# A change to a kernel

A Trainium2 kernel in Tile. Each change is traced through the code before it is run; then its result is given, and at the end why.

## The inputs

From the reference program:

~~~python
D_MODEL = 1024
BATCH = 1
SEQ = 1024
DEPTH = 1
DEC_BATCH = 8
DEC_SEQ = 1
PAST_LEN = 8192
PAGE_SIZE = 128
LRU_WIDTH = D_MODEL
LRU_BLOCKS = 16
LRU_BLOCK = LRU_WIDTH // LRU_BLOCKS
CONV_W = 4
LRU_C = 8.0
N_HEADS = 16
N_KV = 4
HEAD_DIM = D_MODEL // N_HEADS
GROUP = N_HEADS // N_KV
WINDOW = 128
Q_W = N_HEADS * HEAD_DIM
KV_W = N_KV * HEAD_DIM
N_MEM = 256
N_XHEADS = 4
XHEAD_DIM = D_MODEL // N_XHEADS
XW = N_XHEADS * XHEAD_DIM
N_BRANCH = 3
D_FF = -(-8 * D_MODEL // (3 * 256)) * 256
LN_EPS = 1e-5
ALPHA = (2 * DEPTH) ** 0.25
BETA = (8 * DEPTH) ** -0.25
COL_WIDTHS = (LRU_WIDTH, LRU_WIDTH, Q_W, KV_W, KV_W, XW, N_BRANCH * D_MODEL)
SPLIT_IDX = [int(c) for c in np.cumsum(COL_WIDTHS)[:-1]]
IN_COLS = int(sum(COL_WIDTHS))
kernel_name = "hybrid_rglru_swa_memxattn_decode_step"
_drawn_inputs = setup_inputs
def setup_inputs(seed: int = 0) -> dict:
    key = jax.random.key(seed)
    ks = iter(jax.random.split(key, 40))
    nrm = lambda shape, s=1.0: jax.random.normal(next(ks), shape, jnp.float32) * s
    L = DEPTH
    a_init = jax.random.uniform(next(ks), (L, LRU_WIDTH), jnp.float32, 0.9, 0.999)
    return {
        "x_prompt": nrm((BATCH, SEQ, D_MODEL)),
        "x_sample": nrm((DEC_BATCH, DEC_SEQ, D_MODEL)),
        "state_conv": nrm((L, DEC_BATCH, CONV_W - 1, LRU_WIDTH)),
        "state_h": nrm((L, DEC_BATCH, LRU_WIDTH)),
        "cache_win_k": nrm((L, DEC_BATCH, WINDOW, N_KV, HEAD_DIM)),
        "cache_win_v": nrm((L, DEC_BATCH, WINDOW, N_KV, HEAD_DIM)),
        "cache_mem_k": nrm((L, DEC_BATCH, N_MEM, N_XHEADS, XHEAD_DIM)),
        "cache_mem_v": nrm((L, DEC_BATCH, N_MEM, N_XHEADS, XHEAD_DIM)),
        "mem_prompt": nrm((BATCH, N_MEM, D_MODEL)),
        "w_mem_kv": nrm((L, D_MODEL, 2 * XW), D_MODEL ** -0.5),
        "w_in": nrm((L, D_MODEL, IN_COLS), D_MODEL ** -0.5),
        "b_gates": nrm((L, N_BRANCH, D_MODEL), 0.02),
        "conv_w": nrm((L, CONV_W, LRU_WIDTH), CONV_W ** -0.5),
        "conv_b": nrm((L, LRU_WIDTH), 0.02),
        "lru_wa": nrm((L, LRU_BLOCKS, LRU_BLOCK, LRU_BLOCK), LRU_BLOCK ** -0.5),
        "lru_ba": nrm((L, LRU_WIDTH), 0.02),
        "lru_wx": nrm((L, LRU_BLOCKS, LRU_BLOCK, LRU_BLOCK), LRU_BLOCK ** -0.5),
        "lru_bx": nrm((L, LRU_WIDTH), 0.02),
        "lru_lambda": jnp.log(a_init) - jnp.log1p(-a_init),
        "sinks": nrm((L, N_HEADS), 0.5),
        "w_branch": nrm((L, N_BRANCH, D_MODEL, D_MODEL), D_MODEL ** -0.5),
        "w_out": nrm((L, D_MODEL, D_MODEL), BETA * D_MODEL ** -0.5),
        "ln1_g": 1.0 + nrm((L, D_MODEL), 0.02),
        "ln1_b": nrm((L, D_MODEL), 0.02),
        "w_gate_up": nrm((L, D_MODEL, 2 * D_FF), D_MODEL ** -0.5),
        "w_down": nrm((L, D_FF, D_MODEL), BETA * D_FF ** -0.5),
        "ln2_g": 1.0 + nrm((L, D_MODEL), 0.02),
        "ln2_b": nrm((L, D_MODEL), 0.02),
    }
def setup_inputs(seed=0):
    import zlib
    import numpy as np
    out = dict(_drawn_inputs(seed))
    spreads = {}
    factors = {'b_gates': 37.608,
     'lru_ba': 8.0,
     'lru_bx': 7.369,
     'sinks': 30.685,
     'ln1_g': 2.716,
     'ln1_b': 2.797,
     'ln2_g': 7.88,
     'ln2_b': 8.752}
    for name, (base, spread) in spreads.items():
        noise = np.random.default_rng([zlib.crc32(name.encode()), seed]).standard_normal(out[name].shape)
        drawn = base * np.exp(spread * noise) if base else spread * noise
        out[name] = __import__('jax').numpy.asarray(drawn.astype(out[name].dtype))
    for name, factor in factors.items():
        out[name] = (out[name] * factor).astype(out[name].dtype)
    return out
~~~

## The kernel

This version passes the check below. Parts that the changes do not touch are left out, as marked.

~~~python
import math
from contextlib import ExitStack
import concourse.bass as bass
import concourse.tile as tile
from concourse import mybir
F32 = mybir.dt.float32
F32R = mybir.dt.float32r
AF = mybir.ActivationFunctionType
ALU = mybir.AluOpType
AX = mybir.AxisListType
PSUM = bass.MemoryType.PSUM
DRAM = bass.MemoryType.DRAM
P = 128
D = 1024
KT = D // P
TP = 1024
NB = 8
T = TP + NB
CH = ((0, 384), (384, 384), (768, 264))
NM = 256
NF = 22
FPARTS = ((0, 8), (8, 7), (15, 7))
NORM_AT = (0, 3)
BANKS = {"mm": 3, "s": 2, "t": 2, "o": 1}
DEC_VALUES = ((), (), (), (0,1), (2,), (3,), (4, 5), (6, 7))
YR_AFTER = ((2,), (3,), (4,), (5,), (6,), (), (), (7,))
ALPHA = 2.0 ** 0.25
LN_EPS = 1e-5
NEG = -1.0e30
GELU_C = math.sqrt(2.0 / math.pi)
GELU_A = math.sqrt(0.044715)
V_BG, V_CW, V_CB, V_BA, V_BX, V_LAM = 0, 24, 56, 64, 72, 80
V_G1, V_B1, V_G2, V_B2, V_SNK, V_SNKD, V_EPS, V_N = 88, 96, 104, 112, 120, 136, 137, 138
class Builder:
    def __init__(self, ctx, tc, io):
        self.nc = tc.nc
        self.tc = tc
        self.io = io
        self.ctx = ctx
    def slot(self, kind, c, name, n=None):
        return self.slots.tile([P, n or CH[c][1]], F32R, tag=f"{kind}{c}", name=name)
    def bank(self, tag, name):
        return self.psum.tile([P, 512], F32, tag=tag, name=name, bufs=BANKS[tag])
    def split(self, hi, lo, src):
        ins = self.nc.scalar.copy(hi, src).ins
        self.nc.vector.tensor_sub(lo, src, hi.bitcast(F32))
        return ins
    def split_scaled(self, hi, lo, src, scale):
        nc = self.nc
        nc.scalar.mul(hi, src, scale)
        nc.vector.scalar_tensor_tensor(lo, src, scale, hi.bitcast(F32), op0=ALU.mult, op1=ALU.subtract)
    def raw(self, src, n, name):
        r = self.wpool.tile([P, D], F32, tag="wraw", name=name, bufs=self.wb[0])
        self.last_load = self.nc.sync.dma_start(r[:, :n], src).ins
        return r
    def weights(self, src, n, name):
        raw = self.raw(src, n, f"{name}_r")
        hi = self.wpool.tile([P, D], F32R, tag="whi", name=f"{name}_h", bufs=self.wb[1])
        lo = self.wpool.tile([P, D], F32R, tag="wlo", name=f"{name}_l", bufs=self.wb[2])
        self.last_split = self.split(hi[:, :n], lo[:, :n], raw[:, :n])
        return hi, lo
    def mm3(self, ps, terms):
        nc = self.nc
        last = len(terms) - 1
        for i, ((sh, sl), (mh, ml)) in enumerate(terms):
            nc.tensor.matmul(ps, sh, mh, start=i == 0, stop=False)
            nc.tensor.matmul(ps, sh, ml, start=False, stop=False)
            self.last_mm = nc.tensor.matmul(ps, sl, mh, start=False, stop=i == last).ins
    def mm_tile(self, w, act, c, name, tag="mm", nk=KT):
        n = CH[c][1]
        ps = self.bank(tag, name)
        self.mm3(ps[:, :n], [
            ((w[0][:, k * P:(k + 1) * P], w[1][:, k * P:(k + 1) * P]), act[k][c]) for k in range(nk)
        ])
        return ps[:, :n]
    def load_branch(self, src, name):
        nc = self.nc
        act = [[None] * 3 for _ in range(KT)]
        for c, (t0, n) in enumerate(CH):
            for k in range(KT):
                hi, lo = self.slot("H", c, f"{name}h{k}_{c}"), self.slot("L", c, f"{name}l{k}_{c}")
                nc.sync.dma_start(lo.bitcast(F32), src[:, k, t0:t0 + n])
                self.split(hi, lo, lo.bitcast(F32))
                act[k][c] = (hi, lo)
        return act
    def setup(self):
        nc, ctx, tc, io = self.nc, self.ctx, self.tc, self.io
        self.cst = ctx.enter_context(tc.tile_pool(name="cst", bufs=1))
        self.slots = ctx.enter_context(tc.tile_pool(name="slots", bufs=16))
        self.wpool = ctx.enter_context(tc.tile_pool(name="wpool", bufs=3))
        self.wb = (2, 3, 2)
        self.psum = ctx.enter_context(tc.tile_pool(name="psum", bufs=1, space=PSUM))
        self.dram = ctx.enter_context(tc.tile_pool(name="scr", bufs=1, space=DRAM))
        self.ident = self.cst.tile([P, P], F32, name="ident")
        self.mask = self.cst.tile([P, 256], F32, name="mask")
        self.ones = self.cst.tile([P, P], F32R, name="ones")
        self.vec = self.cst.tile([P, V_N], F32, name="vec")
        nc.vector.memset(self.ones.bitcast(F32), 1.0 / D)
    def load_consts(self):
        nc, io = self.nc, self.io
        nc.sync.dma_start(self.vec, io["vec"])
        nc.sync.dma_start(self.ident, io["cst"][:, 0:P])
        nc.sync.dma_start(self.mask, io["cst"][:, P:P + 256])
    def load_x(self, c):
        t0, n = CH[c]
        for k in range(0, KT, 2):
            raw = self.ph.tile([P, TP], F32, tag="cq", name=f"xr{k}_{c}", bufs=6)[:, :2 * n]
            raw = raw.rearrange("p (k t) -> p k t", k=2)
            self.x_loaded = self.nc.sync.dma_start(raw, self.io["xT"][:, k:k + 2, t0:t0 + n]).ins
            for j in range(2):
                hi, lo = self.slot("H", c, f"xh{k + j}_{c}"), self.slot("L", c, f"xl{k + j}_{c}")
                self.split(hi, lo, raw[:, j, :])
                self.x[k + j][c] = (hi, lo)
    def load_mem(self):
        nc, io = self.nc, self.io
        self.memx = []
        for k in range(KT):
            hi, lo = self.slot("H", 0, f"memh{k}", NM), self.slot("L", 0, f"meml{k}", NM)
            if k % 4 == 0:
                raw = self.raw(io["memT"][:, k * NM:(k + 4) * NM], 4 * NM, f"mem{k}")
            self.split(hi, lo, raw[:, (k % 4) * NM:(k % 4 + 1) * NM])
            self.memx.append((hi, lo))
    def mem_kv(self, h):
        nc, io = self.nc, self.io
        mk, mv = [], []
        for m in (2 * h, 2 * h + 1):
            w = self.weights(io["wmk"][m], D, f"wmk{m}")
            ps = self.bank("mm", f"mk{m}")[:, :NM]
            self.mm3(ps, [
                ((w[0][:, k * P:(k + 1) * P], w[1][:, k * P:(k + 1) * P]), self.memx[k]) for k in range(KT)
            ])
            raw = self.sm.tile([P, 256], F32, tag="kvraw", name=f"mkr{m}", bufs=1)
            nc.scalar.copy(raw, ps)
            nc.sync.dma_start(io["o_pmk"][:, m, :], raw)
            hi, lo = self.slot("H", 1, f"mkh{m}", NM), self.slot("L", 1, f"mkl{m}", NM)
            self.split(hi, lo, raw)
            mk.append((hi, lo))
        w = [self.weights(io["wmv"][2 * h + j], D, f"wmv{h}_{j}") for j in range(2)]
        for tt in range(2):
            ps = self.bank("mm", f"mv{h}_{tt}")[:, :256]
            self.mm3(ps, [
                ((self.memx[k][0][:, tt * P:(tt + 1) * P], self.memx[k][1][:, tt * P:(tt + 1) * P]),
                 (w[k // 4][0][:, (k % 4) * 256:(k % 4 + 1) * 256],
                  w[k // 4][1][:, (k % 4) * 256:(k % 4 + 1) * 256])) for k in range(KT)
            ])
            raw = self.sm.tile([P, 256], F32, tag="kvraw", name=f"mvr{h}_{tt}", bufs=1)
            nc.scalar.copy(raw, ps)
            nc.sync.dma_start(io["o_pmv"][:, tt, h * 256:(h + 1) * 256], raw)
            hi, lo = self.slot("H", 2, f"mvh{h}_{tt}", 256), self.slot("L", 2, f"mvl{h}_{tt}", 256)
            self.split(hi, lo, raw)
            mv.append((hi, lo))
        return mk, mv
    def dec_query(self, ps, qd, m, scale):
        self.nc.scalar.mul(qd[:, m * NB:(m + 1) * NB], ps[:, 256:264], scale)
    def mem_query(self, w, q, m, c):
        t0, n = CH[c]
        ps = self.mm_tile(w, self.x, c, f"xq{m}_{c}")
        n = min(n, TP - t0)
        self.split_scaled(q[0][:, t0:t0 + n], q[1][:, t0:t0 + n], ps[:, :n], 1.0 / 16.0)
        if c == 2:
            self.dec_query(ps, self.qdc, m, 1.0 / 16.0)
    def mem_query_tiles(self, m):
        return tuple(self.ph.tile([P, TP], F32R, tag="cq", name=f"cq{e}{m}", bufs=6) for e in "hl")
    def mem_head(self, h, q, mk, mv):
        nc = self.nc
        for half in range(2):
            pt = [self.bank("t", f"cpt{h}_{half}_{kk}") for kk in range(2)]
            for pr in range(2):
                s = self.bank("s", f"cs{h}_{half}_{pr}")
                for u in range(2):
                    qt = half * 4 + pr * 2 + u
                    self.mm3(s[:, u * 256:(u + 1) * 256], [
                        ((q[j][0][:, qt * P:(qt + 1) * P], q[j][1][:, qt * P:(qt + 1) * P]), mk[j]) for j in range(2)
                    ])
                st = self.sm.tile([P, 8], F32, tag="cst", name=f"cst{h}_{half}_{pr}", bufs=4)
                p = self.ph.tile([P, 512], F32, tag="p", name=f"cp{h}_{half}_{pr}", bufs=3)
                nc.vector.tensor_reduce(st[:, 0:2], s.rearrange("p (a b) -> p a b", b=256), axis=AX.X,
                                        op=ALU.max, negate=True)
                for u in range(2):
                    nc.scalar.activation(p[:, u * 256:(u + 1) * 256], s[:, u * 256:(u + 1) * 256], AF.Exp,
# ... lines 181 to 185 left out
                for u in range(2):
                    for kk in range(2):
                        nc.tensor.transpose(pt[kk][:, (pr * 2 + u) * P:(pr * 2 + u + 1) * P],
                                            p[:, u * 256 + kk * P:u * 256 + (kk + 1) * P], self.ident)
            pp = []
            for kk in range(2):
                hi = self.ph.tile([P, 512], F32R, tag="pt", name=f"cph{h}_{half}_{kk}", bufs=4)
                lo = self.ph.tile([P, 512], F32R, tag="pt", name=f"cpl{h}_{half}_{kk}", bufs=4)
                self.split(hi, lo, pt[kk])
                pp.append((hi, lo))
            for j in range(2):
                o = self.bank("o", f"co{h}_{half}_{j}")
                self.mm3(o, [((mv[kk][0][:, j * P:(j + 1) * P], mv[kk][1][:, j * P:(j + 1) * P]), pp[kk])
                             for kk in range(2)])
                ob = self.ph.tile([P, 512], F32, tag="ob", name=f"cob{h}_{half}_{j}", bufs=2)
                nc.scalar.copy(ob, o)
                nc.sync.dma_start(self.scr["c"][:, 2 * h + j, half * 512:(half + 1) * 512], ob)
    def mem_attention(self):
        nc, io = self.nc, self.io
        self.qdc = self.cst.tile([P, KT * NB], F32, name="qdc")
# ... lines 206 to 232 left out
    def win_kv(self):
        nc, io = self.nc, self.io
        self.kd = self.cst.tile([P, 2 * NB], F32, name="kd")
        self.vd = self.cst.tile([NB, 256], F32, name="vd")
        self.vs = []
        w = [self.weights(io["wv"][j], D, f"wv{j}") for j in range(2)]
        for blk in range(9):
            c, off = min(blk // 3, 2), (blk - 3 * min(blk // 3, 2)) * P
            nt = P if blk < 8 else NB
            ps = self.bank("mm", f"v{blk}")[:nt, :256]
            self.mm3(ps, [
                ((self.x[k][c][0][:, off:off + nt], self.x[k][c][1][:, off:off + nt]),
# ... lines 245 to 250 left out
            if blk == 7:
                vraw = self.sm.tile([P, 256], F32, tag="kvraw", name="pwv", bufs=1)
# ... lines 253 to 255 left out
            for half in range(2):
                kind = "H" if blk % 2 == 0 else "L"
                v = self.slots.tile([P, 256], F32R, tag=f"{kind}{half}", name=f"vs{blk}_{half}")
# ... lines 259 to 265 left out
    def win_keys(self, m):
        nc, io = self.nc, self.io
        w = self.weights(io["win"][24 + m], D, f"wk{m}")
        kk = [[self.ph.tile([P, TP], F32R, tag="ks", name=f"ks{m}_{g}_{e}", bufs=5) for e in range(2)]
              for g in range(2)]
        for c, (t0, n) in enumerate(CH):
# ... lines 272 to 280 left out
            if c == 2:
                nc.scalar.copy(self.kd[:, m * NB:(m + 1) * NB], ps[:, 256:264])
                kraw = self.sm.tile([P, P], F32, tag="kvraw", name=f"pwk{m}", bufs=1)
# ... lines 284 to 292 left out
        for c, (t0, n) in enumerate(CH):
# ... lines 294 to 304 left out
    def win_block(self, kv, q, b):
        nc, io = self.nc, self.io
        c, off = min(b // 3, 2), (b - 3 * min(b // 3, 2)) * P
# ... lines 308 to 313 left out
        st = self.sm.tile([P, 24], F32, tag="bst", name=f"bst{kv}_{b}", bufs=4)
        p = self.ph.tile([P, 1024], F32, tag="p", name=f"bp{kv}_{b}", bufs=3)
# ... lines 316 to 342 left out
        for kk in range(nk):
# ... lines 344 to 346 left out
            hi = self.ph.tile([P, 512], F32R, tag="pt", name=f"bph{kv}_{b}_{kk}", bufs=4)
            lo = self.ph.tile([P, 512], F32R, tag="pt", name=f"bpl{kv}_{b}_{kk}", bufs=4)
# ... lines 349 to 352 left out
        for i in range(2):
            ob = self.slots.tile([64, 256], F32, tag="L2", name=f"bob{kv}_{b}_{i}")
# ... lines 355 to 359 left out
    def win_attention(self):
        self.qds = self.cst.tile([P, KT * NB], F32, name="qds")
# ... lines 362 to 376 left out
    def lru_consts(self):
        nc = self.nc
        lam = self.vec[:, V_LAM:V_LAM + KT]
        w = self.cst.tile([P, 8 * KT], F32, name="lruc")
# ... lines 381 to 383 left out
        self.hbg = self.cst.tile([P, 24], F32, name="hbg")
# ... lines 385 to 401 left out
        self.sp4n = self.cst.tile([P, KT], F32, name="sp4n")
        nc.vector.tensor_scalar_mul(self.sp4n, t, -4.0)
    def lru_gelu(self, m):
        nc = self.nc
        w = self.weights(self.io["win"][8 + m], D, f"wyr{m}")
        if m < KT - 1:
            self.ge[m] = [self.slots.tile([P, n], F32, tag=f"H{c}", name=f"ge{m}_{c}") for c, (_, n) in enumerate(CH)]
        else:
            g = self.ph.tile([P, T], F32, tag="xc", name=f"ge{m}", bufs=2)
# ... lines 411 to 418 left out
    def lru_conv(self, m):
        nc, io, ph, vec = self.nc, self.io, self.ph, self.vec
        col = lambda base: vec[:, base + m:base + m + 1]
        big = lambda tag, nm, bufs, dt=F32: ph.tile([P, T], dt, tag=tag, name=f"{nm}{m}", bufs=bufs)
        wx = self.weights(io["win"][m], D, f"wxr{m}")
        wgh = ph.tile([P, 256], F32R, tag="wgh", name=f"wgh{m}", bufs=2)
        wgl = ph.tile([P, 256], F32R, tag="wgl", name=f"wgl{m}", bufs=2)
        self.split(wgh, wgl, self.raw(io["wlru"][m], 256, f"wg{m}")[:, :256])
        xr = ph.tile([P, 3 + T], F32, tag="xr", name=f"xr{m}", bufs=2)
        nc.gpsimd.memset(xr[:, 0:3], 0.0)
        for c, (t0, n) in enumerate(CH):
# ... lines 430 to 446 left out
    def lru_chain(self, m, xc, wgh, wgl, xch, xcl):
        nc, io, ph, vec = self.nc, self.io, self.ph, self.vec
        big = lambda tag, nm, bufs, dt=F32: ph.tile([P, T], dt, tag=tag, name=f"{nm}{m}", bufs=bufs)
# ... lines 450 to 458 left out
        th, sq = big("xt", "th", 2), big("xt", "sq", 2)
# ... lines 460 to 464 left out
        nc.vector.scalar_tensor_tensor(sq, a, 1.0, sq, op0=ALU.add, op1=ALU.mult)
        nc.gpsimd.tensor_scalar(a, th, -1.0, 1.0, op0=ALU.mult, op1=ALU.add)
        nc.vector.scalar_tensor_tensor(ti, ti, 0.5, sq, op0=ALU.mult, op1=ALU.mult)
# ... lines 468 to 473 left out
    def lru_out(self, m, hs):
        row = []
        for c, (t0, n) in enumerate(CH):
            g = hs[:, t0:t0 + n]
            self.nc.vector.scalar_tensor_tensor(g, g, 0.5, self.ge[m][c], op0=ALU.mult, op1=ALU.mult)
            hi, lo = self.slot("H", c, f"ah{m}_{c}"), self.slot("L", c, f"al{m}_{c}")
            self.split(hi, lo, g)
            row.append((hi, lo))
        return row
    def lru(self):
        nc, io = self.nc, self.io
        self.scv = self.cst.tile([P, KT, 3, NB], F32, name="scv")
        self.scvo = self.cst.tile([P, KT, 3, NB], F32, name="scvo")
        self.sh = self.cst.tile([P, KT, NB], F32, name="sh")
        self.sho = self.cst.tile([P, KT, NB], F32, name="sho")
        self.pconv = self.cst.tile([P, KT, 3], F32, name="pconv")
        self.pho = self.cst.tile([P, KT], F32, name="pho")
# ... lines 491 to 507 left out
    def dec_rows(self, qd, m0, dr, name):
        nc = self.nc
        rows = self.sm.tile([NB, 256], F32, tag="drow", name=f"drow_{name}{m0}", bufs=1)
        ps = self.bank("t", f"drt_{name}{m0}")
        for i in range(2):
            nc.tensor.transpose(ps[:NB, i * P:(i + 1) * P], qd[:, (m0 + i) * NB:(m0 + i + 1) * NB], self.ident)
        nc.scalar.copy(rows, ps[:NB, :256])
        nc.sync.dma_start(dr, rows)
    def dec_mem(self, h):
        nc, io, ph = self.nc, self.io, self.dp
        qr = self.dram.tile([NB, 256], F32, name=f"dcq{h}")
        self.dec_rows(self.qdc, 2 * h, qr, "c")
        sc = ph.tile([P, 2, NB], F32, tag="dsc", name=f"dcs{h}", bufs=1)
        for b in range(NB):
            if b % 2 == 0:
                qb = ph.tile([P, 512], F32, tag="dq", name=f"dcq{b}_{h}", bufs=2)
                nc.sync.dma_start(qb.rearrange("p (b d) -> p b d", b=2), qr[b:b + 2, :].partition_broadcast(P))
            kk = ph.tile([P, 512], F32, tag="dk", name=f"dck{b}_{h}", bufs=2)
            nc.sync.dma_start(kk.rearrange("p (t d) -> p t d", t=2),
                              io["cmk"][b, :, h * 256:(h + 1) * 256].rearrange("(t p) d -> p t d", p=P))
            for kt in range(2):
                junk = ph.tile([P, 256], F32, tag="dj", name=f"dcj{b}_{h}_{kt}", bufs=1)
# ... lines 530 to 532 left out
        ps = self.bank("t", f"dct{h}")
        for kt in range(2):
            nc.tensor.transpose(ps[:NB, kt * P:(kt + 1) * P], sc[:, kt, :], self.ident)
        pr = ph.tile([NB, 256], F32, tag="dp", name=f"dcp{h}", bufs=1)
        st = self.sm.tile([P, 8], F32, tag="cst", name=f"dcst{h}", bufs=4)
# ... lines 538 to 541 left out
        pd = self.dram.tile([NB, 256], F32, name=f"dcpd{h}")
        nc.sync.dma_start(pd, pr)
        for b in range(NB):
            if b % 2 == 0:
                pb = ph.tile([P, 512], F32, tag="dq", name=f"dcpb{b}_{h}", bufs=2)
                nc.sync.dma_start(pb.rearrange("p (b k) -> p b k", b=2), pd[b:b + 2, :].partition_broadcast(P))
            vv = ph.tile([P, 512], F32, tag="dk", name=f"dcv{b}_{h}", bufs=2)
            nc.sync.dma_start(vv.rearrange("p (f k) -> p f k", f=2),
                              io["cmvT"][b, h * 256:(h + 1) * 256, :].rearrange("(f p) k -> p f k", p=P))
            for f in range(2):
                junk = ph.tile([P, 256], F32, tag="dj", name=f"dcw{b}_{h}_{f}", bufs=1)
# ... lines 553 to 555 left out
    def dec_win(self):
        nc, io, ph = self.nc, self.io, self.ph
        krow = self.cst.tile([NB, 256], F32, name="krow")
        ps = self.bank("t", "dkt")
# ... lines 560 to 562 left out
        vcol = self.cst.tile([P, 4, NB], F32, name="vcol")
        ps = self.bank("t", "dvt")
# ... lines 565 to 569 left out
        qr = self.dram.tile([NB, D], F32, name="dsq")
# ... lines 571 to 573 left out
        self.dec_sc = ph.tile([P, P], F32, tag="dsc", name="dss", bufs=1)
        self.dec_out = ph.tile([P, KT, NB], F32, tag="dout", name="dso", bufs=1)
    def dec_win_scores(self, b):
        nc, io, ph = self.nc, self.io, self.ph
        kk = ph.tile([P, 512], F32, tag="dk", name=f"dsk{b}", bufs=2)
        nc.sync.dma_start(kk[:, :256], io["cwk"][b])
        nc.sync.dma_start(kk[0:1, :256], self.win_rows[0][b:b + 1, :])
        for hp in range(2):
            qb = ph.tile([P, 512], F32, tag="dq", name=f"dsq{b}_{hp}", bufs=3)
            nc.sync.dma_start(qb, self.dec_q[b:b + 1, hp * 512:(hp + 1) * 512].partition_broadcast(P))
            for j in range(2):
                kv = 2 * hp + j
                junk = ph.tile([P, 256], F32, tag="dj", name=f"dsj{b}_{kv}", bufs=1)
                j3 = junk.rearrange("p (g d) -> p g d", g=4)
                nc.vector.tensor_mul(j3, qb[:, j * 256:(j + 1) * 256].rearrange("p (g d) -> p g d", g=4),
                                     kk[:, kv * 64:(kv + 1) * 64].unsqueeze(1).to_broadcast([P, 4, 64]))
                nc.vector.tensor_reduce(self.dec_sc[:, b * 16 + kv * 4:b * 16 + kv * 4 + 4], j3, axis=AX.X, op=ALU.add)
    def dec_win_turn(self):
        nc, io, ph = self.nc, self.io, self.ph
        for name, cache, row in (("o_swk", "cwk", self.win_rows[0]), ("o_swv", "cwv", self.win_rows[1])):
            nc.sync.dma_start(io[name][:, 0:P - 1, :], io[cache][:, 1:P, :])
            nc.sync.dma_start(io[name][:, P - 1, :], row)
        ps = self.bank("o", "dst")
        nc.tensor.transpose(ps[:, :P], self.dec_sc, self.ident)
        return ps
    def dec_win_softmax(self, ps):
        nc, io, ph = self.nc, self.io, self.ph
        pr = ph.tile([P, P], F32, tag="dp", name="dsp", bufs=1)
        st = self.sm.tile([P, 8], F32, tag="cst", name="dsst", bufs=4)
# ... lines 603 to 611 left out
        self.dec_p = self.dram.tile([NB, 16, P], F32, name="dspd")
        return pr
    def dec_win_values(self, b):
        nc, io, ph = self.nc, self.io, self.ph
        vv = ph.tile([P, 512], F32, tag="dk", name=f"dsv{b}", bufs=2)
        v3 = vv.rearrange("p (v k) -> p v k", v=4)
        for e in range(2):
            nc.sync.dma_start(v3[e * 64:(e + 1) * 64], io["cwvT"][b].rearrange("v d k -> d v k"))
        nc.gpsimd.tensor_copy(v3[:, :, 0], self.win_rows[2][:, :, b])
        for hp in range(2):
            pb = ph.tile([P, 512], F32, tag="dq", name=f"dspb{b}_{hp}", bufs=3)
# ... lines 623 to 626 left out
            for i in range(4):
                m = 4 * hp + i
                junk = ph.tile([P, 256], F32, tag="dj", name=f"dsw{b}_{m}", bufs=1)
# ... lines 630 to 633 left out
    def merge(self, act_a):
        nc, io = self.nc, self.io
        M = [self.acc.tile([P, T], F32, tag="acc", name=f"M{m}", bufs=8) for m in range(KT)]
# ... lines 637 to 639 left out
        def gate(step, br, m):
            n_ = ids[br]
            w = self.weights(io["win"][36 + 8 * n_ + m], D, f"wg{br}{m}")
            ts_ = []
            for c, (t0, n) in enumerate(CH):
                ps = self.mm_tile(w, self.x, c, f"g{br}{m}_{c}", tag=("s", "t", "s")[c])
                t = self.ph.tile([P, CH[c][1]], F32, tag=f"gt{c}", name=f"t{br}{m}_{c}", bufs=2)
                nc.scalar.activation(t, ps, AF.Tanh, bias=self.hbg[:, 8 * n_ + m:8 * n_ + m + 1], scale=0.5)
                ts_.append(t)
            gates[step, m] = ts_
        def product(step, br, m):
            wb = self.weights(io["wbr"][8 * ids[br] + m], D, f"wb{br}{m}")
            for c, (t0, n) in enumerate(CH):
                ps = self.mm_tile(wb, act, c, f"br{br}{m}_{c}")
                t = gates[step, m][c]
                dst = M[m][:, t0:t0 + n]
                if step == 0:
                    nc.vector.scalar_tensor_tensor(dst, t, 1.0, ps, op0=ALU.add, op1=ALU.mult)
                    continue
                nc.vector.scalar_tensor_tensor(t, t, 1.0, ps, op0=ALU.add, op1=ALU.mult)
                nc.vector.tensor_add(dst, dst, t)
                if step == 2:
                    hi, lo = self.slot("H", c, f"mh{m}_{c}"), self.slot("L", c, f"ml{m}_{c}")
                    self.split(hi, lo, dst)
                    merged[m][c] = (hi, lo)
        for step, br in enumerate("acs"):
            gate(step, br, 0)
            gate(step, br, 1)
            if br != "a":
                act = self.load_branch(self.scr[br], f"b{br}")
            for m in range(KT):
                product(step, br, m)
                if m + 2 < KT:
                    gate(step, br, m + 2)
                if step == 0 and m == 0:
                    self.dec_win()
                with self.tc.issue_after(self.last_load), self.tc.issue_after(self.last_mm), \
                        self.tc.issue_after(self.last_split):
                    if step == 0:
                        self.dec_win_scores(m)
                    elif step == 1 and m == 0:
                        ps = self.dec_win_turn()
                    elif step == 1 and m == 1:
                        pr = self.dec_win_softmax(ps)
                    elif step == 1 and m == 2:
                        nc.sync.dma_start(self.dec_p.rearrange("b h k -> (b h) k"), pr)
                    elif step == 1:
                        for b in DEC_VALUES[m]:
                            self.dec_win_values(b)
        return merged
    def resident(self, src, nk, name):
        nc = self.nc
        raw = self.raw(src, nk * P, f"{name}_r")
        out = []
        for c in range(3):
            k0, k1 = 3 * c, min(3 * c + 3, nk)
            n = (k1 - k0) * P
            hi, lo = self.slot("H", c, f"{name}h{c}", n), self.slot("L", c, f"{name}l{c}", n)
            self.split(hi, lo, raw[:, k0 * P:k1 * P])
            out += [(hi[:, i * P:(i + 1) * P], lo[:, i * P:(i + 1) * P]) for i in range(k1 - k0)]
        return out
    def mm_res(self, w, act, c, name, tag="mm"):
        n = CH[c][1]
        ps = self.bank(tag, name)
        self.mm3(ps[:, :n], [(w[k], act[k][c]) for k in range(len(w))])
        return ps[:, :n]
    def col_mean(self, s, n, name):
        nc = self.nc
        hi = self.ph.tile([P, 384], F32R, tag="lh", name=f"{name}h", bufs=1)[:, :n]
        lo = self.ph.tile([P, 384], F32R, tag="ll", name=f"{name}l", bufs=1)[:, :n]
        self.split(hi, lo, s)
        ps = self.bank("o", f"{name}p")[:, :n]
        nc.tensor.matmul(ps, self.ones, hi, start=True, stop=False)
        nc.tensor.matmul(ps, self.ones, lo, start=False, stop=True)
        return ps
    def layer_norm(self, c, r, s1, gcol, emit, name):
        nc, ph = self.nc, self.ph
        n = CH[c][1]
        yield
        mu = self.col_mean(s1, n, f"{name}mu{c}")
        s2 = ph.tile([P, 384], F32, tag="s2", name=f"{name}s2{c}", bufs=1)[:, :n]
        for m in range(KT):
            nc.vector.tensor_sub(r[m], r[m], mu)
            sq = s2 if m == 0 else ph.tile([P, 384], F32, tag="sq", name=f"{name}sq{c}_{m}", bufs=2)[:, :n]
            nc.scalar.activation(sq, r[m], AF.Square)
            if m:
                nc.vector.tensor_add(s2, s2, sq)
        yield
        var = self.col_mean(s2, n, f"{name}va{c}")
        rs = ph.tile([P, 384], F32, tag="rs", name=f"{name}rs{c}", bufs=1)[:, :n]
        nc.scalar.activation(rs, var, AF.Sqrt, bias=self.vec[:, V_EPS:V_EPS + 1])
        nc.vector.reciprocal(rs, rs)
        for m in range(KT):
            nc.vector.scalar_tensor_tensor(r[m], r[m], self.vec[:, gcol + m:gcol + m + 1], rs, op0=ALU.mult,
                                           op1=ALU.mult)
            emit(m, r[m])
    def norm_step(self):
        if self.norm is not None:
            with self.tc.issue_after(self.last_mm):
                next(self.norm, None)
    def norm_start(self, norm):
        self.norm = norm
        next(norm)
    def last_layer_norm(self, c, r, product, gcol, emit):
        nc, ph = self.nc, self.ph
        n = CH[c][1]
        ones = self.ones.bitcast(F32)
        tile_ = lambda tag, name, bufs: ph.tile([P, 384], F32, tag=tag, name=name, bufs=bufs)[:, :n]
        s1, s2 = tile_("s1", "ls1", 1), tile_("s2", "ls2", 1)
        c0 = tile_("xres", "c0", 3)
        e1, e2 = self.bank("t", "le1")[:, :n], self.bank("t", "le2")[:, :n]
        def square(m):
            sq = s2 if m == 0 else tile_("sq", f"lsq{m}", 2)
            nc.scalar.activation(sq, r[m], AF.Square)
            return sq
        def account(m):
            sq = square(m)
            if m == 1:
                SUM.tensor_add(s1, r[0], r[1])
            elif m:
                SUM.tensor_add(s1, s1, r[m])
            if m:
                SUM.tensor_add(s2, s2, sq)
        def shift(m):
            nc.vector.tensor_sub(r[m], r[m], c0)
        SUM = nc.gpsimd
        for m in range(KT):
            ps = product(m)
            if m in NORM_AT:
                self.norm_step()
            nc.vector.scalar_tensor_tensor(r[m], ps, 0.5, r[m], op0=ALU.mult, op1=ALU.add)
            if m == 1:
                nc.vector.tensor_add(s1, r[0], r[1])
            elif m in (2, 3):
                nc.vector.tensor_add(s1, s1, r[m])
            elif m == 4:
                with self.tc.issue_after(self.last_mm):
                    mean = self.col_mean(s1, n, "c0m")
                nc.scalar.mul(c0, mean, 2.0)
                for k in range(KT):
                    shift(k)
                for k in range(5):
                    account(k)
            elif m in (5, 6):
                account(m)
        sq = square(7)
        nc.tensor.matmul(e1, ones, s1, start=True, stop=False)
        nc.tensor.matmul(e2, ones, s2, start=True, stop=False)
        nc.tensor.matmul(e1, ones, r[7], start=False, stop=True)
        nc.tensor.matmul(e2, ones, sq, start=False, stop=True)
        mu, rs = tile_("xres", "lmu", 3), tile_("rs", "lrs", 1)
        nc.scalar.activation(rs, e1, AF.Square)
        nc.scalar.copy(mu, e1)
        nc.vector.tensor_sub(rs, e2, rs)
        nc.scalar.activation(rs, rs, AF.Sqrt, bias=self.vec[:, V_EPS:V_EPS + 1])
        nc.vector.reciprocal(rs, rs)
        for m in range(KT):
            nc.vector.tensor_sub(r[m], r[m], mu)
            nc.vector.tensor_mul(r[m], r[m], rs)
            emit(m, r[m], self.vec[:, gcol + m:gcol + m + 1])
    def out_proj(self, merged):
        nc, io, ph = self.nc, self.io, self.ph
        self.accs = [self.acc.tile([P, T], F32, tag="acc", name=f"acc{m}", bufs=8) for m in range(KT)]
# ... lines 803 to 805 left out
        for c, (t0, n) in enumerate(CH):
            s1 = ph.tile([P, 384], F32, tag="s1", name=f"o1s{c}", bufs=1)[:, :n]
            rs = []
            for m in range(KT):
                if c == 0:
                    w[m] = self.resident(io["wout"][m], KT, f"wo{m}")
                ps = self.mm_res(w[m], merged, c, f"op{m}_{c}", tag=("mm", "s")[m % 2])
                if m in NORM_AT:
                    self.norm_step()
                xr = ph.tile([P, 384], F32, tag="xres", name=f"xres{m}_{c}", bufs=3)[:, :n]
                nc.sync.dma_start(xr, io["xT"][:, m, t0:t0 + n])
                nc.scalar.mul(xr, xr, ALPHA)
                r = self.accs[m][:, t0:t0 + n]
                nc.vector.scalar_tensor_tensor(r, ps, 0.5, xr, op0=ALU.mult, op1=ALU.add)
                if m == 1:
                    nc.vector.tensor_add(s1, rs[0], r)
                elif m > 1:
                    nc.vector.tensor_add(s1, s1, r)
                rs.append(r)
            def emit(m, v, c=c):
                bias = self.vec[:, V_B1 + m:V_B1 + m + 1]
                hi, lo = self.slot("H", c, f"hh{m}_{c}"), self.slot("L", c, f"hl{m}_{c}")
                nc.scalar.activation(hi, v, AF.Identity, bias=bias)
                nc.vector.scalar_tensor_tensor(lo, v, bias, hi.bitcast(F32), op0=ALU.add, op1=ALU.subtract)
                nc.gpsimd.tensor_scalar(v, v, bias, ALPHA, op0=ALU.add, op1=ALU.mult)
                h[m][c] = (hi, lo)
            self.norm_start(self.layer_norm(c, rs, s1, V_G1, emit, "n1"))
        return h
    def ffn(self, h):
        nc, io, ph = self.nc, self.io, self.ph
        def gate_up(f, c, wg, wu, j):
            t0, n = CH[c]
            pg = self.mm_tile(wg, h, c, f"fg{f}_{c}", tag=("s", "t")[c % 2])
            self.norm_step()
            t = ph.tile([P, 384], F32, tag="gt", name=f"ft{f}_{c}", bufs=3)[:, :n]
            nc.scalar.activation(t, pg, AF.Tanh, scale=0.5)
            nc.vector.scalar_tensor_tensor(t, t, 1.0, pg, op0=ALU.add, op1=ALU.mult)
            pu = self.mm_tile(wu, h, c, f"fu{f}_{c}")
            nc.vector.tensor_mul(t, t, pu)
            hi, lo = self.slot("H", c, f"gh{f}_{c}"), self.slot("L", c, f"gl{f}_{c}")
            self.split(hi, lo, t)
            g[j][c] = (hi, lo)
        for p, (f0, nf) in enumerate(FPARTS):
            g = [[None] * 3 for _ in range(nf)]
            todo = []
            for j in range(nf):
                f = f0 + j
                wg = self.weights(io["wgu"][f], D, f"wfg{f}")
# ... lines 854 to 856 left out
            if p < 2:
                for m in range(KT):
                    w = self.weights(io["wdn"][m][:, f0 * P:(f0 + nf) * P], nf * P, f"wd{p}_{m}")
                    for c, (t0, n) in enumerate(CH):
                        ps = self.mm_tile(w, g, c, f"d{p}_{m}_{c}", nk=nf)
                        a = self.accs[m][:, t0:t0 + n]
                        nc.vector.scalar_tensor_tensor(a, ps, 0.5, a, op0=ALU.mult, op1=ALU.add)
        w, self.norm = [None] * KT, None
        for c, (t0, n) in enumerate(CH):
            rs = [self.accs[m][:, t0:t0 + n] for m in range(KT)]
            def product(m, c=c):
                return self.mm_res(w[m], g, c, f"dl{m}_{c}", tag=("mm", "s")[m % 2])
            def emit(m, v, scale=1.0, t0=t0, n=n):
                nc.scalar.activation(v, v, AF.Identity, bias=self.vec[:, V_B2 + m:V_B2 + m + 1], scale=scale)
                nc.sync.dma_start(io["o_y"][:, m, t0:t0 + n], v)
            if c == 2:
                self.last_layer_norm(c, rs, product, V_G2, emit)
                break
            s1 = ph.tile([P, 384], F32, tag="s1", name=f"o2s{c}", bufs=1)[:, :n]
            for m, r in enumerate(rs):
                if c == 0:
                    w[m] = self.resident(io["wdn"][m][:, f0 * P:(f0 + nf) * P], nf, f"wdl{m}")
                ps = product(m)
                if m in NORM_AT:
                    self.norm_step()
                nc.vector.scalar_tensor_tensor(r, ps, 0.5, r, op0=ALU.mult, op1=ALU.add)
                if m == 1:
                    nc.vector.tensor_add(s1, rs[0], r)
                elif m > 1:
                    nc.vector.tensor_add(s1, s1, r)
            self.norm_start(self.layer_norm(c, rs, s1, V_G2, emit, "n2"))
    def build(self):
        nc, tc, io = self.nc, self.tc, self.io
        self.setup()
        self.sm = self.ctx.enter_context(tc.tile_pool(name="sm", bufs=4))
        self.scr = {b: self.dram.tile([P, KT, T], F32, name=f"scr_{b}") for b in "cs"}
        self.cdec = self.cst.tile([P, KT, NB], F32, name="cdec")
        with tc.tile_pool(name="dp", bufs=1) as self.dp:
            with tc.tile_pool(name="ph1", bufs=1) as self.ph:
                self.mem_attention()
            with tc.tile_pool(name="ph2", bufs=1) as self.ph:
                self.win_attention()
        with tc.tile_pool(name="ph3", bufs=1) as self.ph:
            act_a = self.lru()
        with tc.tile_pool(name="acc", bufs=8) as self.acc:
            with tc.tile_pool(name="ph4", bufs=1) as self.ph:
                merged = self.merge(act_a)
            with tc.tile_pool(name="ph5", bufs=1) as self.ph:
                h = self.out_proj(merged)
                self.ffn(h)
_INS = {
    "xT": (P, KT, T), "memT": (P, KT * NM), "wmk": (KT, P, D), "wmv": (8, P, D), "win": (60, P, D), "wv": (2, P, D),
    "wbr": (24, P, D), "wout": (KT, P, D), "wgu": (2 * NF, P, D), "wdn": (KT, P, NF * P), "wlru": (KT, P, 256),
    "vec": (P, V_N), "cst": (P, P + 256), "scv": (P, KT, 3, NB), "sh": (P, KT, NB), "cwk": (NB, P, 256),
    "cwv": (NB, P, 256), "cwvT": (NB, 4, 64, P), "cmk": (NB, NM, D), "cmvT": (NB, D, NM),
}
_OUTS = {
# ... lines 914 to 917 left out
def _pack(i):
    import numpy as np
    f = {k: np.asarray(v) for k, v in i.items()}
    def mtiles(w):
        k, m = w.shape
        return w.reshape(k // P, P, m // P, P).transpose(2, 1, 0, 3).reshape(m // P, P, k)
    def halves(w):
        return w.reshape(2, 4, P, 256).transpose(0, 2, 1, 3).reshape(2, P, D)
    def cols(v):
        return v.reshape(-1, P).T
    o = {}
    x = np.concatenate([f["x_prompt"].reshape(TP, D), f["x_sample"].reshape(NB, D)], axis=0)
# ... lines 930 to 941 left out
    blk = np.zeros((KT, P, 256), np.float32)
    for j, name in enumerate(("lru_wa", "lru_wx")):
        w = f[name][0].reshape(KT, 2, 64, 64)
        for e in range(2):
# ... lines 946 to 948 left out
    o["vec"] = np.concatenate(
        [cols(f["b_gates"][0]), cols(f["conv_w"][0]), cols(f["conv_b"][0]), cols(f["lru_ba"][0]), cols(f["lru_bx"][0]),
         cols(f["lru_lambda"][0]), cols(f["ln1_g"][0]), cols(f["ln1_b"][0]), cols(f["ln2_g"][0]), cols(f["ln2_b"][0]),
         np.broadcast_to(snk, (P, 16)), np.tile(snk, NB).reshape(P, 1), np.full((P, 1), LN_EPS, np.float32)], axis=1)
    q, m = np.arange(P)[:, None], np.arange(256)[None, :]
    band = np.where((m <= q + P) & (m > q), 0.0, NEG).astype(np.float32)
    o["cst"] = np.concatenate([np.eye(P, dtype=np.float32), band], axis=1)
    o["scv"] = f["state_conv"][0].reshape(NB, 3, KT, P).transpose(3, 2, 1, 0)
    o["sh"] = f["state_h"][0].reshape(NB, KT, P).transpose(2, 1, 0)
# ... lines 958 to 961 left out
    o["cmvT"] = f["cache_mem_v"][0].reshape(NB, NM, D).transpose(0, 2, 1)
    return {k: np.ascontiguousarray(v) for k, v in o.items()}
def _unpack(r):
    import numpy as np
# ... lines 966 to 975 left out
    )
    return tuple(np.ascontiguousarray(a) for a in outs)
def _program():
    import concourse.bacc as bacc
    nc = bacc.Bacc("TRN2", target_bir_lowering=False, num_devices=1, dynamic_dma_scratch_size=1024)
    io = {n: nc.dram_tensor(n, s, F32, kind="ExternalInput").ap() for n, s in _INS.items()}
    io.update({n: nc.dram_tensor(n, s, F32, kind="ExternalOutput").ap() for n, s in _OUTS.items()})
    with tile.TileContext(nc) as tc, ExitStack() as ctx:
        Builder(ctx, tc, io).build()
    return nc
def kernel(**inputs):
    from concourse.bass_utils import run_bass_kernel_spmd
    arrays = _pack(inputs)
    nc = _program()
    r = run_bass_kernel_spmd(nc, [arrays], core_ids=[0])
    return _unpack(r.results[0])
~~~

## The check

Each version is built for the chip and then run in the instruction-level simulator with its race detector on. The run must end, and the outputs must be finite and agree with the reference within bounds. A version can fail by a data race, a semaphore race, a deadlock, NaN or inf, wrong values, a read of memory that it has not written, or a refusal by the build. The simulator fills memory that was never written with NaN and refuses most reads of bytes that still belong to an earlier tile. Tile gives a tile its slot at its first write; tiles of one tag take their slots in the order in which the code first writes them, while other ready work may be reordered; a deadlock over slots is found when the kernel is built.

## Change 1, to the kernel above

~~~diff
--- before.py
+++ after.py
@@ -21,6 +21,8 @@
 NF = 22
 FPARTS = ((0, 8), (8, 7), (15, 7))
 NORM_AT = (0, 3)
+LATE = 4
+LAST_CH = ((0, 0, 384), (1, 0, 384), (2, 0, 136), (2, 136, 128))
 BANKS = {"mm": 3, "s": 2, "t": 2, "o": 1}
 DEC_VALUES = ((), (), (), (0,1), (2,), (3,), (4, 5), (6, 7))
 YR_AFTER = ((2,), (3,), (4,), (5,), (6,), (), (), (7,))
@@ -59,13 +61,13 @@
         lo = self.wpool.tile([P, D], F32R, tag="wlo", name=f"{name}_l", bufs=self.wb[2])
         self.last_split = self.split(hi[:, :n], lo[:, :n], raw[:, :n])
         return hi, lo
-    def mm3(self, ps, terms):
+    def mm3(self, ps, terms, closes=True):
         nc = self.nc
         last = len(terms) - 1
         for i, ((sh, sl), (mh, ml)) in enumerate(terms):
             nc.tensor.matmul(ps, sh, mh, start=i == 0, stop=False)
             nc.tensor.matmul(ps, sh, ml, start=False, stop=False)
-            self.last_mm = nc.tensor.matmul(ps, sl, mh, start=False, stop=i == last).ins
+            self.last_mm = nc.tensor.matmul(ps, sl, mh, start=False, stop=closes and i == last).ins
     def mm_tile(self, w, act, c, name, tag="mm", nk=KT):
         n = CH[c][1]
         ps = self.bank(tag, name)
@@ -96,6 +98,8 @@
         self.ones = self.cst.tile([P, P], F32R, name="ones")
         self.vec = self.cst.tile([P, V_N], F32, name="vec")
         nc.vector.memset(self.ones.bitcast(F32), 1.0 / D)
+        self.shift = self.cst.tile([P, P], F32R, name="shift")
+        nc.vector.memset(self.shift.bitcast(F32), -2.0 / 256)
     def load_consts(self):
         nc, io = self.nc, self.io
         nc.sync.dma_start(self.vec, io["vec"])
@@ -714,7 +718,7 @@
         return ps
     def layer_norm(self, c, r, s1, gcol, emit, name):
         nc, ph = self.nc, self.ph
-        n = CH[c][1]
+        n = r[0].shape[1]
         yield
         mu = self.col_mean(s1, n, f"{name}mu{c}")
         s2 = ph.tile([P, 384], F32, tag="s2", name=f"{name}s2{c}", bufs=1)[:, :n]
@@ -740,49 +744,46 @@
     def norm_start(self, norm):
         self.norm = norm
         next(norm)
-    def last_layer_norm(self, c, r, product, gcol, emit):
+    def last_layer_norm(self, n, r, product, gcol, emit):
         nc, ph = self.nc, self.ph
-        n = CH[c][1]
         ones = self.ones.bitcast(F32)
-        tile_ = lambda tag, name, bufs: ph.tile([P, 384], F32, tag=tag, name=name, bufs=bufs)[:, :n]
+        tile_ = lambda tag, name, bufs, dt=F32: ph.tile([P, 384], dt, tag=tag, name=name, bufs=bufs)[:, :n]
         s1, s2 = tile_("s1", "ls1", 1), tile_("s2", "ls2", 1)
-        c0 = tile_("xres", "c0", 3)
+        hi, lo = tile_("lh", "lc0h", 1, F32R), tile_("ll", "lc0l", 1, F32R)
         e1, e2 = self.bank("t", "le1")[:, :n], self.bank("t", "le2")[:, :n]
-        def square(m):
+        def account(m):
             sq = s2 if m == 0 else tile_("sq", f"lsq{m}", 2)
             nc.scalar.activation(sq, r[m], AF.Square)
-            return sq
-        def account(m):
-            sq = square(m)
+            if m == 7:
+                return sq
             if m == 1:
-                SUM.tensor_add(s1, r[0], r[1])
+                nc.gpsimd.tensor_add(s1, r[0], r[1])
             elif m:
-                SUM.tensor_add(s1, s1, r[m])
+                nc.gpsimd.tensor_add(s1, s1, r[m])
             if m:
-                SUM.tensor_add(s2, s2, sq)
-        def shift(m):
-            nc.vector.tensor_sub(r[m], r[m], c0)
-        SUM = nc.gpsimd
+                nc.gpsimd.tensor_add(s2, s2, sq)
         for m in range(KT):
-            ps = product(m)
+            ps = product(m, last=m < LATE)
             if m in NORM_AT:
                 self.norm_step()
+            if m >= LATE:
+                nc.tensor.matmul(ps, self.shift, hi, start=False, stop=False)
+                nc.tensor.matmul(ps, self.shift, lo, start=False, stop=True)
             nc.vector.scalar_tensor_tensor(r[m], ps, 0.5, r[m], op0=ALU.mult, op1=ALU.add)
             if m == 1:
-                nc.vector.tensor_add(s1, r[0], r[1])
-            elif m in (2, 3):
-                nc.vector.tensor_add(s1, s1, r[m])
-            elif m == 4:
+                s = tile_("rs", "lc0", 1)
+                nc.vector.tensor_add(s, r[0], r[1])
+                self.split(hi, lo, s)
+            elif m == LATE - 1:
                 with self.tc.issue_after(self.last_mm):
-                    mean = self.col_mean(s1, n, "c0m")
-                nc.scalar.mul(c0, mean, 2.0)
-                for k in range(KT):
-                    shift(k)
-                for k in range(5):
+                    c0 = self.bank("o", "c0")[:, :n]
+                    nc.tensor.matmul(c0, self.shift, hi, start=True, stop=False)
+                    nc.tensor.matmul(c0, self.shift, lo, start=False, stop=True)
+                for k in range(LATE):
+                    nc.vector.scalar_tensor_tensor(r[k], c0, 0.5, r[k], op0=ALU.mult, op1=ALU.add)
                     account(k)
-            elif m in (5, 6):
-                account(m)
-        sq = square(7)
+            elif m >= LATE:
+                sq = account(m)
         nc.tensor.matmul(e1, ones, s1, start=True, stop=False)
         nc.tensor.matmul(e2, ones, s2, start=True, stop=False)
         nc.tensor.matmul(e1, ones, r[7], start=False, stop=True)
@@ -862,19 +863,23 @@
                         a = self.accs[m][:, t0:t0 + n]
                         nc.vector.scalar_tensor_tensor(a, ps, 0.5, a, op0=ALU.mult, op1=ALU.add)
         w, self.norm = [None] * KT, None
-        for c, (t0, n) in enumerate(CH):
+        for i, (c, off, n) in enumerate(LAST_CH):
+            t0 = CH[c][0] + off
             rs = [self.accs[m][:, t0:t0 + n] for m in range(KT)]
-            def product(m, c=c):
-                return self.mm_res(w[m], g, c, f"dl{m}_{c}", tag=("mm", "s")[m % 2])
+            gi = [(hi[:, off:off + n], lo[:, off:off + n]) for hi, lo in (g[k][c] for k in range(nf))]
+            def product(m, last=True, i=i, n=n, gi=gi):
+                ps = self.bank(("mm", "s")[m % 2], f"dl{m}_{i}")[:, :n]
+                self.mm3(ps, [(w[m][k], gi[k]) for k in range(nf)], last)
+                return ps
             def emit(m, v, scale=1.0, t0=t0, n=n):
                 nc.scalar.activation(v, v, AF.Identity, bias=self.vec[:, V_B2 + m:V_B2 + m + 1], scale=scale)
                 nc.sync.dma_start(io["o_y"][:, m, t0:t0 + n], v)
-            if c == 2:
-                self.last_layer_norm(c, rs, product, V_G2, emit)
+            if i == len(LAST_CH) - 1:
+                self.last_layer_norm(n, rs, product, V_G2, emit)
                 break
-            s1 = ph.tile([P, 384], F32, tag="s1", name=f"o2s{c}", bufs=1)[:, :n]
+            s1 = ph.tile([P, 384], F32, tag="s1", name=f"o2s{i}", bufs=1)[:, :n]
             for m, r in enumerate(rs):
-                if c == 0:
+                if i == 0:
                     w[m] = self.resident(io["wdn"][m][:, f0 * P:(f0 + nf) * P], nf, f"wdl{m}")
                 ps = product(m)
                 if m in NORM_AT:
@@ -884,7 +889,7 @@
                     nc.vector.tensor_add(s1, rs[0], r)
                 elif m > 1:
                     nc.vector.tensor_add(s1, s1, r)
-            self.norm_start(self.layer_norm(c, rs, s1, V_G2, emit, "n2"))
+            self.norm_start(self.layer_norm(i, rs, s1, V_G2, emit, "n2"))
     def build(self):
         nc, tc, io = self.nc, self.tc, self.io
         self.setup()
~~~

### Trace

**Step 1. Hunks in order.**
- Constants: `LATE = 4` and `LAST_CH`, which cuts the 264-column chunk 2 into (0,136) and (136,128).
- `mm3`: new `closes=True` argument, which feeds `stop=closes and i == last`.
- `setup`: new cst tile `shift` [P, P] F32R, 512 B per partition, memset to -2/256.
- `layer_norm`: `n` comes from `r[0].shape[1]`.
- `last_layer_norm`: takes `n`; drops the `xres` tile `c0`; adds tiles `lc0h` (tag `lh`, bufs 1), `lc0l` (tag `ll`, bufs 1), `lc0` (tag `rs`, bufs 1) and a PSUM tile `c0` (tag `o`, one bank). It adds matmuls with `shift` and makes `account(7)` return `sq`.
- `ffn` tail: loops over `LAST_CH`; `product` uses slices `gi` and the `mm`/`s` banks; `s1` and the norms are named by `i`.

**Step 2. Do the chunks cover all columns once?** With `t0 = CH[c][0] + off`, the starts are 0, 384, 768 and 904, and the widths are 384, 384, 136 and 128. The ends are 384, 768, 904 and 1032 = T. The slices `hi[:, off:off + n]` of chunk 2 are 0:136 and 136:264, inside the 264-column slot. For `i=0`, `resident` fills all eight `w[m]`; later trips reuse them. Coverage is exact.

**Step 3. Is `n` right in `layer_norm` for both callers?** In `out_proj`, `r = self.accs[m][:, t0:t0 + n]`, so `shape[1]` is 384, 384 or 264. In `ffn`, it is 384, 384 or 136. The parameter `c` now serves only names. This closes.

**Step 4. Is the shift arithmetic right?** At m=1, `s = r[0] + r[1]`, 256 features per column. The product of `shift` with `s` is (-2/256) times the sum over 128 partitions, which is -2 mean, where mean is over those 256 features. For k below 4, `r = 0.5*c0 + r` gives r - mean. For m from 4 to 7 the shift joins `ps`, and `0.5*ps + r` again subtracts mean. All eight rows lose the same amount, and a layer norm is unchanged by that. -2/256 is a power of two, and `hi` plus `lo` carries `s`. The values would be right.

**Step 5. Is the accumulation group legal?** For m=4, `product(m, last=False)` starts with `start=True` on its first matmul and leaves `stop=False` at the end. The two shift matmuls use `start=False`, the second with `stop=True`. Each tile has its own 2 KiB bank, and no other group starts there. The PSUM page of the Trainium skill says that `first_mm` clears the bits and that `last_mm` behaves as 0x0. The shift matmuls therefore add. The operands are `shift` F32R and `hi`/`lo` F32R, both in SBUF; the output is F32 PSUM, 128 columns. `shift` is written by the memset in `setup` before any read.

**Step 6. Are `s1` and `s2` fully written?** For k=0, `account` writes `s2` by Square. For k=1, GpSimd writes `s1` from `r[0]`, `r[1]`, already shifted in the loop. From k=2 to 6 both accumulate. m=7 returns `sq` before any sum, and the closing matmuls add `r[7]` and `sq`. The GpSimd operands are all SBUF. Nothing is missing.

**Step 7. What else uses tags `lh` and `ll` while `lc0h` lives?** `col_mean` does: `hi = self.ph.tile([P, 384], F32R, tag="lh", ... bufs=1)`, and the same for `ll`. The generator pending on entry is the norm of i=2, started by `self.norm_start(...)`, which stops at the first `yield`. By hand:
- m=0: `norm_step` runs `mu = self.col_mean(...)`. It writes `n2mu2h` and `n2mu2l`, then one `o` bank, then the subtractions and squares, and stops at the second `yield`.
- m=1: `self.split(hi, lo, s)` first writes `lc0h` and `lc0l`. They take the only slots, once the mean matmuls have read the previous tiles.
- m=2: nothing on these tags.
- m=3: product, then since 3 is in `NORM_AT`, `norm_step` runs `var = self.col_mean(s2, ...)`, whose split first writes `n2va2h` (tag `lh`) and `n2va2l` (tag `ll`).
- m=3, later: `c0` is taken from tag `o`, and its matmuls read `hi` and `lo`.
- m=4 to 7: two more reads of `hi` and `lo` in each trip.

The tiles `lc0h` and `lc0l` are created before the loop, but a slot is given at the first write, so the m=1 position is the one that counts.

**Step 8. Can `n2va2h` get its slot?** Its slot is held by `lc0h` until every accessor is done, among them the `c0` matmuls of m=3 and the shift matmuls of m=4 to 7. Could those run ahead of the variance? Tag `o` has `BANKS["o"] = 1`. In code order its first writes are `n2mu2p`, then `n2va2p`, then `c0`. The matmul that writes `n2va2p` reads `n2va2h`. `c0` can be first written only after `n2va2p` has had the bank and been read by `nc.scalar.activation(rs, var, AF.Sqrt, ...)`. The cycle is: write of `n2va2h` waits for the release of `lc0h`; that waits for the `c0` matmul; that waits for the `o` bank after `n2va2p`; that waits for `n2va2h`. No reordering of other ready work breaks it.

**Step 9. Did the old code have this wait?** The old `c0` lived in `xres` with three slots. Its `col_mean(s1, n, "c0m")` took `lh`, `ll` and `o` at m=4, after the m=3 variance, and read them at once. The long life across a `norm_step` is new.

**Step 10. Tag `rs`.** `lc0` is first written at m=1 and last read by the split at m=1. The norm's `rs` at m=3 can follow it, and `lrs` comes after that. This tag alone makes no cycle.

**Step 11. Tags `s1`, `s2`, `sq`.** In the last call `s1` is first written at m=3 (k=1), after the mean's split has read `o2s2`. `s2` is first written at k=0 of m=3, after the variance's split has read its own `s2`, in code order. `e1` and `e2` use the two `t` banks once `gate_up` is done. These close.

**Step 12. Space.** Growth is 512 B per partition in cst. The total cannot be formed, since several pools have left-out lines.

**Step 13. Weighing.** Arithmetic, coverage, accumulation and operands hold in the printed lines; the left-out part of `ffn` does not touch the tail loop. The one fault is the single-slot pair `lh`/`ll` held from m=1 through m=7 while the variance of i=2 asks for it at m=3, closed into a cycle by the one-bank tag `o`. It holds on every schedule and would be met when slots are assigned, before any value is computed. The forecast is a deadlock found at the build.

Verdict before the run: it deadlocks (chance of passing: 3 in 100).

### Result

The version deadlocked.

~~~text
DeadlockException: Deadlock detected!
Tile n2va2h_20505 (needed by I-20507, InstTensorCopy from kernel.py::47) is waiting for a slot of tag 'lh' of pool 'ph5' (bufs=1); all of that tag's slots are held by lc0h_20368.
If the tiles on a line above must be live at the same time, raise bufs= for their tag or give some of them another tag.
  line 994, in kernel: nc = _program()
  line 988, in _program: with tile.TileContext(nc) as tc, ExitStack() as ctx:
~~~

## Trying a fix

Steps 7 and 8 found this fault: `n2va2h` wants the single slot of tag `lh` (bufs=1) that `lc0h` holds. The long-lived pair needs slots outside `lh` and `ll`; `xres` already has three, and only `lmu` uses it here.

~~~diff
--- before.py
+++ after.py
@@ -750,5 +750,5 @@
         tile_ = lambda tag, name, bufs, dt=F32: ph.tile([P, 384], dt, tag=tag, name=name, bufs=bufs)[:, :n]
         s1, s2 = tile_("s1", "ls1", 1), tile_("s2", "ls2", 1)
-        hi, lo = tile_("lh", "lc0h", 1, F32R), tile_("ll", "lc0l", 1, F32R)
+        hi, lo = tile_("xres", "lc0h", 3, F32R), tile_("xres", "lc0l", 3, F32R)
         e1, e2 = self.bank("t", "le1")[:, :n], self.bank("t", "le2")[:, :n]
         def account(m):
~~~

The variance split at m=3 finds `lh` and `ll` free, so `n2va2p` is written and read, and `c0` then gets the `o` bank. `lc0h`, `lc0l` and `lmu` fill exactly three `xres` slots, whose `out_proj` users are finished. The tiles have the same 1536 bytes, so ph5 does not grow. The remaining risks are the 512 bytes of `shift` in cst, with space totals partly left out, and a fault in a left-out line. Chance of passing: 88 in 100.

The patched version passed the check.

The pass confirms that the deadlock is gone, that no second one stood behind it, and that the build accepts the 512 bytes of `shift` with the pair in `xres`; the patched version was not run on a chip. The patch cures the fault: `lc0h` and `lc0l` no longer hold what the variance needs, and the shift matmuls stay. It gives up nothing visible.

## Why change 1 failed

The deciding rule comes from the check's description: Tile gives a tile its slot at its first write, and tiles of one tag are first written in code order. A tile held in a single-slot tag therefore must not need, for any of its uses, anything that waits for the tag's next tile. Before the change `col_mean` was the only user of `lh` and `ll`, and its two matmuls read each pair at once.

On a chip. The build stops while the instructions are being ordered, so no program exists and nothing reaches a chip.

The trace in hindsight. Steps 7 and 8 decided it, and both hold: slots taken at m=1, asked for again at m=3, and the circle closed through the single `o` bank. The message shows only the tile, the tag and the holder; the link through tag `o` is read from the code.

The patched version's pass agrees with steps 2 to 6, 10 and 11. It also answers the space question that step 12 left open: the patch adds nothing to `ph5`, and the 512 bytes of `shift` fit. Step 13 leaned on the left-out part of `ffn` not touching the tail loop, and the pass is consistent with that.

To carry over. When a change keeps a tile of a single-slot tag live across a call that resumes a generator, list that generator's remaining first writes in the same tag, and check whether any of the holder's uses waits, through the slots of another tag or through data, for one of those writes.
